# A change to a kernel

A Trainium2 kernel in raw Bass. Each change is traced through the code before it is run; then its result is given, and at the end why.

## The inputs

From the reference program:

~~~python
D_MODEL = 2048
BATCH = 1
SEQ = 512
DEPTH = 2
DEC_BATCH = 8
DEC_SEQ = 8
PAST_LEN = 2048
PAGE_SIZE = 128
D_A = D_MODEL // 2
HD_A = 64
N_Q_A = D_A // HD_A
N_KV_A = 4
GROUP_A = N_Q_A // N_KV_A
WINDOW = 128
D_B = D_MODEL // 2
DK_B = 128
DV_B = 128
H_B = D_B // DV_B
D_QKV_B = 2 * H_B * DK_B + H_B * DV_B
DN_CONV = 4
DN_CHUNK = 64
D_C = D_MODEL
CF_CONV = 31
N_EVEN = (DEPTH + 1) // 2
N_ODD = DEPTH // 2
D_IN_EVEN = N_Q_A * HD_A + 2 * N_KV_A * HD_A + D_A + D_QKV_B + 2 * H_B + D_B
D_IN_ODD = 3 * D_C
EPS = 1e-6
kernel_name = 'hybrid_swa_gdn_conformer_step'
_drawn_inputs = setup_inputs
def setup_inputs(seed: int = 0) -> dict:
    key = jax.random.key(seed)
    ks = jax.random.split(key, 24)
    f32 = jnp.float32
    def nrm(k, shape, scale):
        return jax.random.normal(k, shape, f32) * scale
    buf = min(WINDOW, PAST_LEN)
    dt = jnp.exp(jax.random.uniform(ks[12], (N_EVEN, H_B), f32, math.log(1e-3), math.log(1e-1)))
    return {
        'x_prompt': nrm(ks[0], (BATCH, SEQ, D_MODEL), 1.0),
        'x_sample': nrm(ks[1], (DEC_BATCH, DEC_SEQ, D_MODEL), 1.0),
        'cache_win_k': nrm(ks[2], (N_EVEN, DEC_BATCH, buf, N_KV_A, HD_A), 1.0),
        'cache_win_v': nrm(ks[3], (N_EVEN, DEC_BATCH, buf, N_KV_A, HD_A), 1.0),
        'state_dn': nrm(ks[4], (N_EVEN, DEC_BATCH, H_B, DK_B, DV_B), 0.1),
        'state_dn_conv': nrm(ks[5], (N_EVEN, DEC_BATCH, DN_CONV - 1, D_QKV_B), 1.0),
        'state_cf_conv': nrm(ks[6], (N_ODD, DEC_BATCH, CF_CONV - 1, D_C), 1.0),
        'norm_gain': 1.0 + nrm(ks[7], (DEPTH, D_MODEL), 0.02),
        'w_in_even': nrm(ks[8], (N_EVEN, D_MODEL, D_IN_EVEN), D_MODEL ** -0.5),
        'w_out_even': nrm(ks[9], (N_EVEN, D_A + D_B, D_MODEL), (D_A + D_B) ** -0.5),
        'attn_sinks': nrm(ks[10], (N_EVEN, N_Q_A), 0.5),
        'dn_conv_w': nrm(ks[11], (N_EVEN, DN_CONV, D_QKV_B), DN_CONV ** -0.5),
        'dn_a_log': jnp.log(jax.random.uniform(ks[13], (N_EVEN, H_B), f32, 1.0, 16.0)),
        'dn_dt_bias': dt + jnp.log(-jnp.expm1(-dt)),
        'dn_norm_gain': 1.0 + nrm(ks[14], (N_EVEN, DV_B), 0.02),
        'w_in_odd': nrm(ks[15], (N_ODD, D_MODEL, D_IN_ODD), D_MODEL ** -0.5),
        'w_out_odd': nrm(ks[16], (N_ODD, D_C, D_MODEL), D_C ** -0.5),
        'cf_conv_w': nrm(ks[17], (N_ODD, CF_CONV, D_C), CF_CONV ** -0.5),
        'cf_conv_b': nrm(ks[18], (N_ODD, D_C), 0.02),
        'cf_ln_gain': 1.0 + nrm(ks[19], (N_ODD, D_C), 0.02),
        'cf_ln_bias': nrm(ks[20], (N_ODD, D_C), 0.02),
        'final_norm_gain': 1.0 + nrm(ks[21], (D_MODEL,), 0.02),
    }
def setup_inputs(seed=0):
    import zlib
    import numpy as np
    out = dict(_drawn_inputs(seed))
    spreads = {}
    factors = {'attn_sinks': 32.622,
     'dn_norm_gain': 7.064,
     'cf_conv_b': 4.439,
     'cf_ln_gain': 31.198,
     'cf_ln_bias': 30.246,
     'final_norm_gain': 7.609}
    for name, (base, spread) in spreads.items():
        noise = np.random.default_rng([zlib.crc32(name.encode()), seed]).standard_normal(out[name].shape)
        drawn = base * np.exp(spread * noise) if base else spread * noise
        out[name] = jnp.asarray(drawn.astype(out[name].dtype))
    for name, factor in factors.items():
        out[name] = (out[name] * factor).astype(out[name].dtype)
    return out
~~~

## The kernel

This version passes the check below. Parts that the changes do not touch are left out, as marked.

~~~python
from contextlib import ExitStack
import numpy as np
import concourse.bass as bass
from concourse import mybir
F32 = mybir.dt.float32
F32R = mybir.dt.float32r
ALU = mybir.AluOpType
ACT = mybir.ActivationFunctionType
AX_X = mybir.AxisListType.X
P = 128
D = 2048
KT = D // P
# ... lines 13 to 15 left out
NS = NB * NT
HP, HS = SEQ // 2, NS // 2
HALF = HP + HS
TOK = 2 * HALF
H = 8
W = 128
EPS = 1e-6
# ... lines 23 to 28 left out
N_HEAD, N_KV, N_Q, N_ZA = 1, 1 + 4 * H, 5 + 4 * H, 13 + 4 * H
# ... lines 30 to 32 left out
N_OUT1 = N_Z1 + KT
N_TILES = N_OUT1 + KT
C_ID, C_TRI, C_ONE = 0, 128, 256
# ... lines 36 to 46 left out
P_G0, P_G1, P_GF = 0, 16, 32
# ... lines 48 to 55 left out
N_PARAM = P_SINKS + 1
# ... lines 57 to 59 left out
    def at(self, name, it=0):
# ... lines 61 to 122 left out
def by_slot(order, after):
    plan, last = {}, 0
    for n in order:
        last = max(last, _at[after[n]])
# ... lines 127 to 148 left out
NORM_START, NORM_VG, NORM_LN, NORM_END = 0, 1, 3, 4
SUMS_START, SUMS_VG, SUMS_MEAN, SUMS_LN, SUMS_END = 1, 2, 4, 5, 6
# ... lines 151 to 156 stand in the diff
    return (c // 2) * HALF + (c % 2) * P
def hybrid_step(nc, x, wt, w_ab, const, param, dn_prev, state_in, k_cache, v_cache, cf_prev,
                y, win_k, win_v, dn_out, dnc_out, cf_out, cfs_out, swk_out, swv_out, sdn_out):
    x1_dram = nc.dram_tensor("x1_scratch", (KT, P, TOK), F32, kind="Internal").ap()
    g_dram = nc.dram_tensor("gate_rows", (H, SEQ), F32, kind="Internal").ap()
    with ExitStack() as ctx:
        def sb(name, shape, dt=F32):
            return ctx.enter_context(nc.sbuf_tensor(name, shape, dt))
        def sem(name):
            return ctx.enter_context(nc.semaphore(name))
        act_hi = sb("act_hi", [P, KT, TOK], F32R)
        act_lo = sb("act_lo", [P, KT, TOK], F32R)
        full = sb("full", [P, KT, TOK])
# ... lines 170 to 173 left out
        par = sb("par", [P, N_PARAM])
        small = sb("small", [P, 464])
        arena = sb("arena", [P, 12076])
        acc = ctx.enter_context(nc.psum_tensor("acc", [P, 2, 2, 512], F32))
        gp = ctx.enter_context(nc.psum_tensor("gp", [P, 4, 512], F32))
        ident, tri, ones = cst[:, C_ID:C_ID + P], cst[:, C_TRI:C_TRI + P], cst[:, C_ONE:C_ONE + P]
# ... lines 180 to 186 left out
        def bank4(lo, n=1):
# ... lines 188 to 227 left out
        on = fa[:, 3584:4096].rearrange("p (c t) -> p c t", t=P)
# ... lines 229 to 263 left out
        w_used = sem("w_used")
        acc_free = [sem("acc_free0"), sem("acc_free1")]
        ahi_done, alo_even, alo_odd = sem("ahi_done"), sem("alo_even"), sem("alo_odd")
        scaled, sq_used = sem("scaled"), sem("sq_used")
        sq_done, sq_summed = sem("sq_done"), sem("sq_summed")
        ones_set = sem("ones_set")
        norm_sum, var_ready, root = sem("norm_sum"), sem("var_ready"), sem("root")
        half_done, half_added = sem("half_done"), sem("half_added")
        root_wide, root_out = sem("root_wide"), sem("root_out")
# ... lines 273 to 285 left out
        gated, halved = sem("gated"), sem("halved")
# ... lines 287 to 304 left out
        fin_stored = sem("fin_stored")
# ... lines 306 to 350 left out
        sqb = [arena[:, 0:TOK], arena[:, TOK:2 * TOK]]
        res = [arena[:, 2 * TOK:3 * TOK], arena[:, 3 * TOK:4 * TOK]]
        ssq, rstd = arena[:, 4 * TOK:5 * TOK], arena[:, 5 * TOK:6 * TOK]
        rstd_ps = mean_ps = gp[:, 0:2, 0:HALF]
# ... lines 355 to 359 left out
        prod = [arena[:, o + 8 * TOK + i * SEQ:o + 8 * TOK + (i + 1) * SEQ] for i in range(3)]
        pacc = arena[:, o + 8 * TOK + 3 * SEQ:o + 8 * TOK + 4 * SEQ]
        c_odd = arena[:, o + 8 * TOK + 4 * SEQ:o + 8 * TOK + 4 * SEQ + NS]
        tg = [arena[:, 3 * TOK:4 * TOK], arena[:, o + TOK:o + 2 * TOK]]
        csum = ssq
        ms6, r6, one_col = tiny(6), tiny(6), tiny(1)
# ... lines 366 to 371 stand in the diff
        assert ZRING * TOK <= 6 * TOK + 2 * SEQ
        def acc_of(s):
# ... lines 374 to 379 stand in the diff
            return ap.unsqueeze(1).to_broadcast([ap.shape[0], g, ap.shape[1]])
        @block.sync
        def _(sp):
            def weights(n):
                for half in range(2):
                    sp.wait_ge(wlo_done, 2 * (n - N_HEAD) + half - 1)
                    sp.dma_start(w_raw[:, half, :], wt[n - N_HEAD, :, half * 1024:(half + 1) * 1024]) \
                        .then_inc(raw_in[half], 16)
            def first_weights(half):
                sp.dma_start(w_raw[:, half, :], wt[0, :, half * 1024:(half + 1) * 1024]).then_inc(raw_in[half], 16)
            first_weights(0)
            sp.dma_start(par[:, P_G0:P_G0 + KT], param[:, P_G0:P_G0 + KT]).then_inc(gain_in, 16)
            for i in range(8):
                sp.dma_start(full[:, 2 * i:2 * i + 2, :], x[2 * i:2 * i + 2].rearrange("k p t -> p k t")) \
                    .then_inc(x_in[i], 16)
                if i == 1:
                    sp.dma_start(wab, w_ab.rearrange("p (k c) -> p k c", c=32)).then_inc(wab_in, 16)
                if i == 2:
                    first_weights(1)
                if i == 4:
                    sp.dma_start(par[:, P_G1:N_PARAM], param[:, P_G1:N_PARAM]).then_inc(par_in, 16)
            sp.dma_start(ident, const[:, C_ID:C_ID + P]).then_inc(ident_in, 16)
            weights(N_HEAD + 1)
            sp.dma_start(cst[:, C_TRI:N_CONST], const[:, C_TRI:N_CONST]).then_inc(cst_in, 16)
            sp.dma_start(dnc[:, :, 1:9, :], dn_prev).then_inc(prev_in, 16)
            for n in range(N_HEAD + 2, N_Q):
                weights(n)
            def sampled_state(h):
                if h == 0:
                    sp.wait_ge(dve_h.sem, dve_h.at("y", H - 1))
                    sp.wait_ge(state_out, 16 * H)
                    sp.wait_ge(dnc_stored, 16)
                if h == 2:
                    sp.wait_ge(samp_dve, SD["Xt"])
# ... lines 414 to 422 left out
            for s in sdn_stored:
                sp.wait_ge(s, 16 * (H // 4))
            sp.wait_ge(ys_done, 1)
            sp.dma_start(kc, k_cache.rearrange("r p b t -> p r b t")).then_inc(kc_in, 16)
            sp.dma_start(vc, v_cache.rearrange("p (b d) -> p b d", b=NB)).then_inc(vc_in, 16)
            for n in range(N_ZA + 1, N_OUT0):
                weights(n)
            def out_section(n0, source):
                weights(n0)
                weights(n0 + 1)
                if n0 == N_OUT0:
                    sp.wait_ge(gated, 1)
                    sp.wait_ge(out_small, 16 * n_small)
                    sp.wait_ge(vnew_stored, 32)
                else:
                    sp.wait_ge(acc_free[0], N_VG // 2 + 1 + KT)
                    sp.wait_ge(x1_stored, 16 * X1_STORES)
                for j in range(2):
                    sp.dma_start(res[j], source[j]).then_inc(res_in[j], 16)
                for i in range(0, KT // 2 - 1):
                    for j in range(2):
                        weights(2 * i + (n0 + 2 + j))
                        sp.wait_ge(acc_free[1 - j], i + ((n0 + j) // 2 + 1))
                        sp.dma_start(res[j], source[2 * i + 2 + j]).then_inc(res_in[j], 16)
            out_section(N_OUT0, x)
            for i in range(0, KT // 2):
                for b in range(2):
                    weights(4 * i + (N_VG + 2 * b))
                    weights(4 * i + (N_VG + 2 * b + 1))
                    sp.wait_ge(u_free[b], i + 1)
                    sp.dma_start(u_s[b][:, :, 0:CP], cf_prev[2 * i + b]).then_inc(uprev_in[b], 16)
            for n in range(N_Z1, N_OUT1):
                weights(n)
            out_section(N_OUT1, x1_dram)
# ... lines 457 to 463 stand in the diff
        def _(pe):
            def proj(m, s, e, frees_act=False):
# ... lines 466 to 468 left out
                if e == 0 and not (isinstance(m, int) and m == 0):
                    pe.wait_ge(acc_free[s], m)
                for k in (2 * e, 2 * e + 1):
                    wk = slice(k * P, (k + 1) * P)
# ... lines 473 to 476 left out
                if e % 4 == 3:
                    ins.then_inc(w_used, 1)
# ... lines 479 to 483 left out
            def first_tile(n, turn):
                m, s = n // 2, n % 2
                pe.wait_ge(wlo_done, 4 * m + 2 * s)
                pe.wait_ge(acc_free[s], m)
                order = split_order(turn)
                for step in range(KT + LOW_LAG[turn]):
                    for low, pos in ((False, step), (True, step - LOW_LAG[turn])):
# ... lines 491 to 493 left out
                        wk = slice(k * P, (k + 1) * P)
                        if low:
                            pe.wait_ge((alo_even, alo_odd)[k % 2], LO_BASE[turn] + pos // 2 + 1)
                        else:
                            pe.wait_ge(ahi_done, HI_BASE[turn] + pos + 1)
                        for j, (w, a) in enumerate([(w_hi, act_lo)] if low else [(w_hi, act_hi), (w_lo, act_hi)]):
                            for i in range(2):
                                ins = pe.matmul(acc[:, s, i, 0:HALF], w[:, s, wk], a[:, k, i * HALF:(i + 1) * HALF],
                                                start=(not low and pos == 0 and j == 0), stop=(low and pos == KT - 1))
                ins.then_inc(w_used, 2)
            def sum_channels(source):
                for i in range(2):
# ... lines 506 to 530 stand in the diff
                    if a == 0 and k % 8 == 0:
                        pe.wait_ge(wlo_done, 2 * (n - N_HEAD) + k // 8 + 1)
                    if a == 0 and k == 0:
# ... lines 534 to 540 stand in the diff
                    if a == 0 and k == KT - 1:
                        ins.then_inc(half_done, 1)
                    for at, step in between:
                        if at == k:
                            step()
            def half_part(turn, n, a, low, between=()):
                m, s = n // 2, n % 2
                for k in range(KT):
                    wk = slice(k * P, (k + 1) * P)
                    if low:
# ... lines 551 to 553 left out
                        if a == 1 and k % 8 == 7:
                            ins.then_inc(w_used, 1)
                    else:
                        if a == 0 and k % 8 == 0:
                            pe.wait_ge(wlo_done, 2 * (n - N_HEAD) + k // 8 + 1)
                        if a == 0 and k == 0 and m:
                            pe.wait_ge(acc_free[s], m)
# ... lines 561 to 579 left out
            def start_tile():
                lag = LOW_LAG[0]
                for step in range(KT + lag):
                    if step < KT:
                        k = step
                        wk = slice(k * P, (k + 1) * P)
# ... lines 586 to 595 left out
                    if k >= 0:
                        wk = slice(k * P, (k + 1) * P)
                        pe.wait_ge((alo_even, alo_odd)[k % 2], k // 2 + 1)
                        for i in range(2):
                            ins = pe.matmul(acc[:, 1, i, 0:HALF], w_hi[:, 1, wk], act_lo[:, k, token_half(i)],
                                            start=False, stop=(k == KT - 1))
                    if step < KT and step % 4 == 3:
                        gate_columns(step // 4)
                ins.then_inc(w_used, 2)
# ... lines 605 to 615 stand in the diff
                pe.wait_ge(ab_out, 1)
                pe.wait_ge(cst_in, 16)
# ... lines 618 to 636 left out
            def head_step(it, kb, name):
# ... lines 638 to 660 left out
                    pe.wait_ge(dve_h.sem, dve_h.at("X" if l == FIRST else f"X{l - 1}", it))
# ... lines 662 to 688 left out
                    pe.wait_ge(dve_h.sem, dve_h.at("on", it))
# ... lines 690 to 703 left out
                elif name[0] == "u":
                    c = int(name[1])
                    pe.wait_ge(dve_h.sem, dve_h.at(f"X{LEVELS - 1}" if c == 0 else f"r{c}", it))
# ... lines 707 to 709 left out
            def head_unit(hp, it=None, kb=0):
                for ti in range(4):
                    for e in range(8):
                        proj(2 * hp + (1 + ti) // 2, (1 + ti) % 2, e)
                        if 8 * ti + e == 0 and not (isinstance(it, int) and it == 0):
# ... lines 715 to 717 left out
            for ti in (2, 3):
                for e in range(8):
# ... lines 720 to 726 stand in the diff
                head_unit(2 * i + 2, 2 * i + 1, 1)
                head_unit(2 * i + 3, 2 * i + 2, 0)
            head_unit(8, 7, 1)
            def samp_step(name, g=None):
                pair = lambda g: slice(2 * g, 2 * g + 2)
                col = lambda g: slice(g * P, (g + 1) * P)
                head_rows = [slice(i * NS, (i + 1) * NS) for i in range(2)]
# ... lines 734 to 903 left out
            def out_section(n0, turn):
# ... lines 905 to 908 left out
                norm = NORM_VG if turn == 1 else NORM_END
# ... lines 910 to 933 left out
            channel_sums(ssq, True, False)
            pe.wait_ge(ln_sq, KT)
            channel_sums(sqb[1], False, True).then_inc(norm_sum, 1)
            tile_of((N_Z1 + 6) // 2, (N_Z1 + 6) % 2)
            spread_roots(NORM_LN)
            for i in range((N_Z1 + 7) // 2, N_OUT1 // 2):
                tile_of(i, 0)
                tile_of(i, 1)
# ... lines 942 to 955 stand in the diff
            def next_split(m, s, e):
                if e in (0, 4):
                    split_hi(m + s, 1 - s, e // 4)
            def tile_done(m, s):
                act.wait_ge(w_used, 4 * m + (2 * s + 2))
            def act_split(turn, first=0, last=KT):
                for k in split_order(turn)[first:last]:
# ... lines 963 to 965 left out
                    else:
                        act.wait_ge(gated, 2 if k == 7 else 1)
                    if e % 4 == 3:
                        act.wait_ge(w_used, 2 * (N_OUT0 if turn == 1 else N_OUT1) - 1 + half)
# ... lines 970 to 972 left out
            def half_split(turn, a, first, last):
                for k in range(first, last):
                    act.wait_ge(scaled, SCALED[turn] + KT * a + k + 1)
                    copy(act_hi[:, k, token_half(a)], full[:, k, token_half(a)]).then_inc(ahi_done, 1)
            def start_hi(k):
                act.wait_ge(x_in[k // 2], 16)
                copy(act_hi[:, k, :], full[:, k, :], par[:, P_G0 + k:P_G0 + k + 1]).then_inc(ahi_done, 1)
            def start_square(k):
                if k >= 8:
                    act.wait_ge(sq_used, k - 7)
                act.activation(sq_start[k % 8], full[:, k, :], ACT.Square).then_inc(sq_done, 1)
            split_hi(0, 1, 0)
            act.wait_ge(gain_in, 16)
            for k in range(KT):
                start_hi(k)
                if k == 6:
# ... lines 989 to 997 stand in the diff
            copy(halves(ab_t[:, SEQ:TOK]), gp[:, 2:4, HP:HALF]).then_inc(ab_copied, 1)
            def head_act(it, kb, name):
                if name in ("ksq", "qsq"):
                    act.wait_ge(pe_h.sem, pe_h.at("kv_tok", it))
                    bank, lo = (0, 0) if name == "ksq" else (3, 4)
                    for c in range(NC):
                        ins = act.activation(kq_sq[:, lo + c, :], gp[:, bank, c * P:(c + 1) * P], ACT.Square,
                                             accum_out=kqsum[:, lo + c:lo + c + 1])
# ... lines 1006 to 1034 left out
            def z_gate(hp):
                act.wait_ge(acc_free[0], 2 * hp + 3)
# ... lines 1037 to 1049 left out
            for ti in range(1, 4):
                for e in range(8):
                    next_split((1 + ti) // 2, (1 + ti) % 2, e)
                    if ti == 2 and e == 4:
                        act.wait_ge(prep, 1)
                        act.activation(sp_e, xm, ACT.Exp).then_inc(act_t.sem, 1)
                        act.activation(tb, ab_tok[:, :, 8:16], ACT.Tanh, scale=0.5)
# ... lines 1057 to 1063 stand in the diff
                        act.activation(gates[:, :, KEK:KEL + 1, :], gates[:, :, KEK:KEL + 1, :], ACT.Exp) \
                           .then_inc(prep_act, 1)
                    if e == 6:
# ... lines 1067 to 1092 left out
            def att_exp(u):
                c = (u // 2) % 4
                lo = 0 if c else P
# ... lines 1096 to 1169 left out
            act.wait_ge(acc_free[1 - n % 2], (n - 1) // 2 + 1)
            act.activation(halves(za_t), acc_of(n % 2), ACT.Tanh, scale=0.5).then_inc(z_tanh, 1)
            def out_section(n0, turn):
                def post(j, jp, first=False):
                    if isinstance(j, int):
                        act.wait_ge(acc_free[(n0 + j) % 2], (n0 + j) // 2 + 1)
                    if not first:
                        act.wait_ge(sq_summed, SUM_BASE[turn] + j - 1)
                    act.activation(sqb[jp], full[:, j, :], ACT.Square).then_inc(sq_done, 1)
# ... lines 1179 to 1188 left out
                for i in range(0, KT // 2 - 2):
                    for b in range(2):
                        n = n0 + 3 + b
                        for half in range(2):
                            split_hi(i + (n + 1) // 2, (n + 1) % 2, half)
                        act.wait_ge(acc_free[1 - b], i + ((n0 + 2 + b) // 2 + 1))
                        post(2 * i + 2 + b, b)
                post_half(n0, turn, KT - 2, 0)
                post_half(n0, turn, KT - 1, 0)
            def post_half(n0, turn, j, a):
                if a == 0:
                    act.wait_ge(half_added, 2 * (turn // 2) + j - (KT - 3))
# ... lines 1201 to 1207 stand in the diff
            out_section(N_OUT0, 1)
            half_split(2, 0, 0, 4)
            post_half(N_OUT0, 1, KT - 2, 1)
            split_hi(N_VG // 2, N_VG % 2, 0)
            half_split(2, 0, 4, 8)
            split_hi(N_VG // 2, N_VG % 2, 1)
            half_split(2, 0, 8, 12)
            split_hi((N_VG + 1) // 2, (N_VG + 1) % 2, 0)
# ... lines 1216 to 1219 left out
            def gate(m, s, j, b, first=False):
                act.wait_ge(w_used, 4 * m + (2 * s + 2))
                if not first:
                    act.wait_ge(acc_free[0], j + N_VG // 2)
                act.activation(halves(tg[b]), acc_of(s), ACT.Sigmoid).then_inc(acc_free[1], 1)
            def taps(j, b, part):
                act.wait_ge(acc_free[0], j + (N_VG // 2 + 2))
# ... lines 1227 to 1260 left out
            def affine(k):
# ... lines 1262 to 1267 left out
                act.activation(sqb[k % 2], full[:, k, :], ACT.Tanh).then_inc(ln_tanh, 1)
            for t in range(KT + 1):
# ... lines 1270 to 1281 left out
                for k in LN_SQ.get(t, ()):
# ... lines 1283 to 1285 left out
                    act.activation(sqb[k % 2], full[:, k, :], ACT.Square).then_inc(ln_sq, 1)
# ... lines 1287 to 1295 left out
            out_section(N_OUT1, 3)
            post_half(N_OUT1, 3, KT - 2, 1)
# ... lines 1298 to 1304 stand in the diff
            def order(ins):
                dve_t.inc(ins)
            def fence():
                dve.wait_ge(dve_t.sem, dve_t.now())
            def tt(out, a, b, op):
                return dve.tensor_tensor(out, a, b, op)
            def stt(out, a, scalar, b, op0, op1):
                return dve.scalar_tensor_tensor(out=out, in0=a, scalar=scalar, in1=b, op0=op0, op1=op1)
            def ts(out, a, s0_, s1_=None, op0=ALU.mult, op1=None):
                if s1_ is None:
                    return dve.tensor_scalar(out, a, s0_, None, op0)
                return dve.tensor_scalar(out, a, s0_, s1_, op0, op1)
# ... lines 1317 to 1327 left out
            def token_norm(norm, sums):
                dve.wait_ge(norm_sum, sums)
                sums_ps = gp[:, 0, HALF:HALF + 6] if norm == NORM_START else gp[:, 3, 0:6]
                ts(ms6, sums_ps, 1.0 / D, EPS, MUL, ADD).then_inc(var_ready, 1)
                dve.wait_ge(root, norm + 1)
# ... lines 1333 to 1345 stand in the diff
                tt(act_lo[:, k, th], full[:, k, th], act_hi[:, k, th].bitcast(F32), SUB).then_inc(alo_even, 1)
            def start_lo(k):
                dve.wait_ge(ahi_done, k + 1)
                stt(act_lo[:, k, :], full[:, k, :], par[:, P_G0 + k:P_G0 + k + 1], act_hi[:, k, :].bitcast(F32), MUL,
# ... lines 1350 to 1362 left out
            tt(wab, wab, per_row(par[:, P_G0:P_G0 + KT], 32), MUL).then_inc(wab_scaled, 1)
# ... lines 1364 to 1378 left out
            ts(lb, par[:, P_LNB:P_LNB + KT], 0.5).then_inc(halved, 1)
# ... lines 1380 to 1382 left out
            def scaled_gates():
# ... lines 1384 to 1423 left out
            def gate_inputs():
# ... lines 1425 to 1434 left out
            def gate_scalars():
# ... lines 1436 to 1443 left out
            def gate_factors():
# ... lines 1445 to 1455 left out
            def gate_minus():
# ... lines 1457 to 1511 left out
            def head_dve(it, kb, name):
# ... lines 1513 to 1544 left out
                    dve.wait_ge(dve_h.sem, dve_h.at("mc", it))
# ... lines 1546 to 1557 left out
                elif name[0] == "X":
# ... lines 1559 to 1561 left out
                    if l < LEVELS - 1:
                        part = half_blocks(x_d.rearrange("p c t -> p (c t)"), l, 0)
                        ins = tt(part, part, half_blocks(gp[:, 2, 0:NC * HP2], l, 0), SUB)
                        if l not in IN_BLOCKS:
                            b_ = 1 << l
                            for h_ in diagonal:
                                part = xt[h_, :, h_][:, :, b_:2 * b_]
# ... lines 1569 to 1603 left out
                else:
                    pe_at("o_chan")
                    dve.wait_ge(z_put, it + 1)
                    dst = halves(full[:, 8 + it, :])[:, :, 0:HP]
                    ins = stt(dst, gp[:, 0, :].rearrange("p (a t) -> p a t", a=2), dng, dst, MUL, MUL)
                ins.then_inc(dve_h.sem, 1)
            def head_unit(hp, it=None, kb=0, convs=True):
                for ti in range(0 if hp else 1, 4):
                    for e in range(8):
# ... lines 1613 to 1621 left out
                        elif (ti, e) in GATE_STEPS:
                            GATE_STEPS[ti, e]()
# ... lines 1624 to 1627 left out
                                evacuate_kv(ti - 1)
                        if convs and ti and 2 <= e <= 5:
                            conv_tap(hp, 1 - kb, ti - 1, e - 2)
# ... lines 1631 to 1637 stand in the diff
                head_unit(2 * i + 2, 2 * i + 1, 1)
                head_unit(2 * i + 3, 2 * i + 2, 0)
            head_unit(8, 7, 1, convs=False)
            head_dve(H - 1, 1, "y")
            def samp_dve_step(name):
# ... lines 1643 to 1645 left out
                wide = lambda s_: by_pair(2)[:, :, s_ * NS:(s_ + 1) * NS]
# ... lines 1647 to 1708 left out
            def samp_out():
                dve.wait_ge(samp_pe, SPE["o_chan"])
                for a_ in range(2):
                    dst = full[:, 8:16, a_ * HALF + HP:(a_ + 1) * HALF]
# ... lines 1713 to 1715 left out
            def att_bias(u):
                r, c, jj = u // 8, (u // 2) % 4, u % 2
                lo = 0 if c else P
# ... lines 1719 to 1733 left out
            def att_probs(u):
                lo = 0 if (u // 2) % 4 else P
# ... lines 1736 to 1742 left out
            def za_product(i):
                n = N_ZA + i
                dve.wait_ge(z_tanh, H + i + 1)
                order(stt(halves(za_t), halves(za_t), 1.0, acc_of(n % 2), ADD, MUL))
                dve.wait_ge(attn_out, 8 * (i // 4 + 1))
                fence()
                dst = halves(full[:, i, :])[:, :, 0:HP]
                stt(dst, halves(za_t)[:, :, 0:HP], 0.5, dst, MUL, MUL)
                dve.tensor_copy(zs_samp[:, i], halves(za_t)[:, :, HP:HALF]).then_inc(acc_free[n % 2], 1)
# ... lines 1752 to 1784 left out
            def gate_samples(first, last):
                for a_ in range(2):
                    dst = full[:, first:last, a_ * HALF + HP:(a_ + 1) * HALF]
                    ins = stt(dst, zs_samp[:, first:last, a_, :], 0.5, dst, MUL, MUL)
                return ins
            own = lambda n_: dve.wait_ge(sa_dve, SAD[n_])
            for t in range(16):
                n = N_Q + t
                for e in range(8):
# ... lines 1794 to 1812 left out
                    if e == 4 and t > 8:
                        za_product(t - 9)
                        if t == 15:
                            own("out1")
                            for n_ in (N_ZA + 5, N_ZA + 6):
                                dve.wait_ge(acc_free[n_ % 2], n_ // 2 + 1)
                            gate_samples(0, 7).then_inc(gated, 1)
                    next_split(n // 2, n % 2, e)
            for pos in range(0, 11, 2):
# ... lines 1822 to 1830 stand in the diff
                    dve.wait_ge(res_in[jp], 16 * rnd + (16 if turn == 1 else 16 + 8 * KT))
                    tt(halves(full[:, j, :]), acc_of(s), halves(res[jp]), ADD).then_inc(acc_free[s], 1)
                for k in split_order(turn)[12 if turn == 1 else 10::2]:
                    act_lo_even(turn, k)
                for half in range(2):
                    split_lo((n0 + 1) // 2, (n0 + 1) % 2, half)
# ... lines 1837 to 1843 left out
                for i in range(0, KT // 2 - 2):
                    for b in range(2):
                        n = n0 + 3 + b
                        add_residual(i + (n - 1) // 2, (n - 1) % 2, 2 * i + 2 + b, b, i + 1)
                        for half in range(2):
                            split_lo(i + (n + 1) // 2, (n + 1) % 2, half)
# ... lines 1850 to 1862 stand in the diff
            half_roots(NORM_VG, 0)
            dve.wait_ge(x1_stored, 16 * KT)
            dve.wait_ge(root_out, NORM_VG + 1)
# ... lines 1866 to 1884 left out
            dve.wait_ge(root_out, NORM_VG + 2)
# ... lines 1886 to 1903 left out
            def conv_taps(j, b, rnd, taps):
                for k in taps:
                    wk = cfw[:, j, k:k + 1]
# ... lines 1907 to 2019 left out
        def _(pool):
# ... lines 2021 to 2024 left out
            def tt(out, a, b, op=ALU.mult):
                return pool.tensor_tensor(out, a, b, op)
# ... lines 2027 to 2031 left out
            def act_lo_odd(turn):
                for pos, k in list(enumerate(split_order(turn)))[1::2]:
                    pool.wait_ge(ahi_done, HI_BASE[turn] + pos + 1)
# ... lines 2035 to 2037 left out
            pool.memset(mhalf[:, 0:8], -0.5).then_inc(acc_free[0], 1)
            pool.memset(mhalf[:, 8:16], -0.5).then_inc(w_used, 2)
            order(pool.memset(eps_p2, EPS * P * P))
            def inverse_root(norm, cols=slice(0, 6)):
                pool.wait_ge(var_ready, norm + 1)
                tt(r6[:, cols], ms6[:, cols], mh[:, cols], ALU.pow).then_inc(root, 1)
            def half_lo_odd(turn, a, first, last):
                th = token_half(a)
                for k in range(first, last, 2):
# ... lines 2047 to 2053 stand in the diff
            fence()
            inverse_root(NORM_START)
            order(pool.memset(cin_p[:, 0:3], 0.0))
# ... lines 2057 to 2059 left out
            dnw = par[:, P_DNW:P_DNW + 12 * H].rearrange("p (h t) -> p h t", h=H)
# ... lines 2061 to 2069 left out
            def take_last(hp, j):
                m, s = 2 * hp + (1 + j) // 2, (1 + j) % 2
                pool.wait_ge(acc_free[s], m + 1)
# ... lines 2073 to 2075 left out
            def head_pool(it, name):
                own = lambda n: pool.wait_ge(pool_h.sem, pool_h.at(n, it))
                dv = lambda n: pool.wait_ge(dve_h.sem, dve_h.at(n, it))
# ... lines 2079 to 2097 left out
                    ins = tt(bp, bn, nrm[:, 0:4])
                elif name == "B":
                    dv("Mt")
# ... lines 2101 to 2107 stand in the diff
                    ins = tt(mtl[l % 2], mt, per_group(cst[:, lo:lo + P], 4))
                elif name == "f1":
                    own("qnrm")
# ... lines 2111 to 2232 left out
            pool.wait_ge(acc_free[(N_Q + 7) % 2], (N_Q + 7) // 2 + 1)
# ... lines 2234 to 2242 left out
            def out_section(turn):
                act_lo_odd(turn)
                base, summed = SQ_BASE[turn], SUM_BASE[turn]
                for j in range(2):
                    pool.wait_ge(sq_done, base + j + 1)
                    if j == 0:
                        pool.tensor_copy(ssq, sqb[0]).then_inc(sq_summed, 1)
                    else:
                        pool.wait_ge(sq_summed, summed + 1)
                        tt(ssq, ssq, sqb[1], ALU.add).then_inc(sq_summed, 1)
                for i in range(0, KT // 2 - 2):
                    for b in range(2):
                        pool.wait_ge(sq_done, 2 * i + (base + 3 + b))
                        pool.wait_ge(sq_summed, 2 * i + (summed + 2 + b))
                        tt(ssq, ssq, sqb[b], ALU.add).then_inc(sq_summed, 1)
# ... lines 2258 to 2262 left out
                inverse_root(NORM_VG if turn == 1 else NORM_END, slice(0, 3))
                if turn == 1:
                    half_lo_odd(2, 0, 1, 3)
# ... lines 2266 to 2272 stand in the diff
            out_section(1)
            def conv_tile(j, b, rnd):
                pool.wait_ge(acc_free[0], j + (N_VG // 2 + 2))
# ... lines 2276 to 2289 left out
            def sum_tile(j, source, ready):
                pool.wait_ge(ready, j + 1)
                if isinstance(j, int) and j == 0:
                    return pool.tensor_copy(csum, source).then_inc(c_summed, 1)
                pool.wait_ge(c_summed, j)
                tt(csum, csum, source, ALU.add).then_inc(c_summed, 1)
            conv_tile(0, 0, 0)
            conv_tile(1, 1, 0)
            pool.wait_ge(scaled, SCALED_END)
# ... lines 2299 to 2304 left out
            pool.wait_ge(norm_sum, SUMS_MEAN)
# ... lines 2306 to 2424 left out
~~~

## The check

Each version is built for the chip and then run in the instruction-level simulator with its race detector on. The run must end, and the outputs must be finite and agree with the reference within bounds. A version can fail by a data race, a semaphore race, a deadlock, NaN or inf, wrong values, a read of memory that it has not written, or a refusal by the build. The simulator fills memory that was never written with NaN and refuses most reads of bytes that still belong to an earlier tile.

## Change 1, to the kernel above

~~~diff
--- before.py
+++ after.py
@@ -151,6 +151,7 @@
 SCALED = (0, 0, 0)
 SCALED_END = 2 * KT
 X1_STORES = KT + 2
+LAST_SPLIT = 320
 def split_order(turn):
     return [*range(6), *range(8, KT), 6, 7] if turn == 1 else list(range(KT))
 def blk(c):
@@ -366,6 +367,8 @@
         r6_wide = arena[:, 4 * TOK:4 * TOK + 6 * P].rearrange("p (c t) -> p c t", t=P)
         NORM_CHUNKS = [a * HALF + o_ for a in range(2) for o_ in (0, P, HALF - P)]
         HALF_CHUNKS = (range(0, 3), range(3, 6))
+        LAST_NORM_CHUNKS = [0, P, LAST_SPLIT - P, LAST_SPLIT, TOK - P]
+        LAST_CHUNKS = (range(0, 3), range(3, 5))
         r6_half = [arena[:, i * TOK:i * TOK + 3 * P].rearrange("p (c t) -> p c t", t=P) for i in (5, 4)]
         HALF_ROOTS = [r6_half[0][:, c, :] for c in range(3)] + [r6_half[1][:, c, :] for c in range(3)]
         zring = [arena[:, o + (2 + i) * TOK:o + (3 + i) * TOK] for i in range(ZRING)]
@@ -374,6 +377,10 @@
             return acc[:, s, :, 0:HALF]
         def token_half(a):
             return slice(a * HALF, (a + 1) * HALF)
+        def part(a, last):
+            return (slice(0, LAST_SPLIT), slice(LAST_SPLIT, TOK))[a] if last else token_half(a)
+        def part_width(a, last):
+            return (LAST_SPLIT, TOK - LAST_SPLIT)[a] if last else HALF
         def per_row(ap, n):
             return ap.unsqueeze(2).to_broadcast([ap.shape[0], ap.shape[1], n])
         def per_group(ap, g):
@@ -457,7 +464,7 @@
             for a, first, step in ((0, 0, 1), (1, 1, 2)):
                 for k in range(first, KT, step):
                     sp.wait_ge(scaled, SCALED_END + KT * a + k + 1)
-                    sp.dma_start(y[k][:, token_half(a)], full[:, k, token_half(a)]).then_inc(fin_stored, 16)
+                    sp.dma_start(y[k][:, part(a, True)], full[:, k, part(a, True)]).then_inc(fin_stored, 16)
             for s, v in finals:
                 sp.wait_ge(s, v)
         @block.tensor
@@ -506,25 +513,29 @@
                     ins = pe.matmul(gp[:, i, 0:HALF], ones, source[:, i * HALF:(i + 1) * HALF],
                                     start=True, stop=True)
                 ins.then_inc(norm_sum, 1)
-            def channel_sums(source, start, stop, chunks=range(6), sums=gp[:, 3, :]):
+            def channel_sums(source, start, stop, chunks=range(6), sums=gp[:, 3, :], last=False):
                 for c in chunks:
-                    lo = NORM_CHUNKS[c]
+                    lo = (LAST_NORM_CHUNKS if last else NORM_CHUNKS)[c]
                     ins = pe.matmul(sums[:, c:c + 1], source[:, lo:lo + P], one_col, start=(start and c == chunks[0]),
                                     stop=(stop and c == chunks[-1]))
                 return ins
             def spread_roots(norm, chunks=range(6)):
                 pe.wait_ge(root_wide, norm + 1)
+                last = norm >= NORM_END
                 for c in chunks:
-                    lo = NORM_CHUNKS[c]
+                    a = int(c >= 3)
+                    lo = (LAST_NORM_CHUNKS if last else NORM_CHUNKS)[c] - part(a, last).start
                     wide = r6_wide[:, c, :] if len(chunks) == 6 else HALF_ROOTS[c]
-                    ins = pe.matmul(gp[:, lo // HALF, lo % HALF:lo % HALF + P], wide, ident,
+                    ins = pe.matmul(gp[:, a, lo:lo + P], wide, ident,
                                     start=True, stop=True)
                 ins.then_inc(root_out, 1)
             def half_sums(turn, a):
                 pe.wait_ge(sq_summed, SUM_BASE[turn] + KT - 1 + a)
-                channel_sums(ssq, True, False, HALF_CHUNKS[a])
+                last = turn == 3
+                chunks = (LAST_CHUNKS if last else HALF_CHUNKS)[a]
+                channel_sums(ssq, True, False, chunks, last=last)
                 pe.wait_ge(sq_done, SQ_BASE[turn] + KT + 2 * a)
-                channel_sums(sqb[1], False, True, HALF_CHUNKS[a]).then_inc(norm_sum, 1)
+                channel_sums(sqb[1], False, True, chunks, last=last).then_inc(norm_sum, 1)
             def half_tile(n, a, between=()):
                 m, s = n // 2, n % 2
                 for k in range(KT):
@@ -534,7 +545,8 @@
                         pe.wait_ge(acc_free[s], m)
                     wk = slice(k * P, (k + 1) * P)
                     for j, (w, x_) in enumerate(((w_hi, act_hi), (w_hi, act_lo), (w_lo, act_hi))):
-                        ins = pe.matmul(acc[:, s, a, 0:HALF], w[:, s, wk], x_[:, k, token_half(a)],
+                        ins = pe.matmul(acc[:, s, a, 0:part_width(a, n >= N_OUT1)], w[:, s, wk],
+                                        x_[:, k, part(a, n >= N_OUT1)],
                                         start=(k == 0 and j == 0), stop=(k == KT - 1 and j == 2))
                     if a == 1 and k % 8 == 7:
                         ins.then_inc(w_used, 1)
@@ -605,11 +617,11 @@
             start_tile()
             for e in range(8):
                 proj(1, 0, e)
-                if e == 3:
+                if e == 4:
                     pe.wait_ge(ones_set, 1)
                     pe.wait_ge(sq_used, KT)
                     channel_sums(ssq_start, True, True, range(6), gp[:, 0, HALF:]).then_inc(norm_sum, 1)
-                if e == 5:
+                if e == 6:
                     pe.wait_ge(ident_in, 16)
                     spread_roots(NORM_START)
             def gates_by_token():
@@ -720,7 +732,7 @@
                     proj((1 + ti) // 2, (1 + ti) % 2, e)
                     if (ti, e) == (2, 2):
                         gates_by_token()
-                    if (ti, e) == (2, 7):
+                    if (ti, e) == (3, 1):
                         gate_sums()
             head_unit(1, 0, 0)
             for i in range(0, 3):
@@ -942,14 +954,14 @@
             tile_of(N_OUT1 // 2, 0, frees_act=True)
             out_section(N_OUT1, 3)
             half_sums(3, 1)
-            spread_roots(NORM_END + 1, HALF_CHUNKS[1])
+            spread_roots(NORM_END + 1, LAST_CHUNKS[1])
         @block.scalar
         def _(act):
             def copy(out, in_, scale=1.0):
                 return act.activation(out, in_, ACT.Copy, scale=scale)
             def split_hi(m, s, half):
                 act.wait_ge(raw_in[half], 32 * m + 16 * s)
-                if not (isinstance(m, int) and m == 0):
+                if 2 * m + s > N_HEAD + 1:
                     act.wait_ge(w_used, 4 * m + (2 * s - 3 + half))
                 hs_ = slice(half * 1024, (half + 1) * 1024)
                 copy(w_hi[:, s, hs_], w_raw[:, half, :]).then_inc(whi_done, 1)
@@ -989,9 +1001,10 @@
                     split_hi(0, 1, 1)
                 if k > 6:
                     start_square(k - 7)
-                if k in (13, 15):
-                    split_hi(1, 0, (k - 13) // 2)
-            for k in range(KT - 7, KT):
+            split_hi(1, 0, 0)
+            start_square(KT - 7)
+            split_hi(1, 0, 1)
+            for k in range(KT - 6, KT):
                 start_square(k)
             act.wait_ge(gate_cols, 1)
             copy(halves(ab_t[:, 0:SEQ]), gp[:, 2:4, 0:HP])
@@ -1057,7 +1070,7 @@
                         act.activation(ea, par[:, P_ALOG:P_ALOG + 8], ACT.Exp)
                         act.wait_ge(act_t.sem, 1)
                         act.activation(sp_e, sp_e, ACT.Ln, bias=1.0).then_inc(prep_act, 1)
-                    if ti == 3 and e == 2:
+                    if ti == 3 and e == 3:
                         act.wait_ge(prep, 3)
                         act.activation(egl_s, egl_s, ACT.Exp)
                         act.activation(gates[:, :, KEG, :], gates[:, :, KEG, :], ACT.Exp)
@@ -1201,7 +1214,7 @@
                     act.wait_ge(sq_summed, SUM_BASE[turn] + j - 1)
                 else:
                     act.wait_ge(acc_free[(n0 + j) % 2], (n0 + j) // 2 + 1)
-                th = token_half(a)
+                th = part(a, turn == 3)
                 act.activation(sqb[j % 2][:, th], full[:, j, th], ACT.Square).then_inc(sq_done, 1)
                 if turn == 1:
                     act.dma_start(x1_dram[j][:, th], full[:, j, th]).then_inc(x1_stored, 16)
@@ -1298,7 +1311,7 @@
             post_half(N_OUT1, 3, KT - 1, 1)
             for k in range(0, KT, 2):
                 act.wait_ge(scaled, SCALED_END + KT + k + 1)
-                act.dma_start(y[k][:, token_half(1)], full[:, k, token_half(1)]).then_inc(fin_stored, 16)
+                act.dma_start(y[k][:, part(1, True)], full[:, k, part(1, True)]).then_inc(fin_stored, 16)
             act.wait_ge(fin_stored, 32 * KT)
         @block.vector
         def _(dve):
@@ -1333,13 +1346,16 @@
                 dve.tensor_copy(r6_wide, per_row(r6, P)).then_inc(root_wide, 1)
             def half_variance(norm, sums, a):
                 dve.wait_ge(norm_sum, sums)
-                ts(ms6[:, 3 * a:3 * a + 3], gp[:, 3, 3 * a:3 * a + 3], 1.0 / D, EPS, MUL, ADD).then_inc(var_ready, 1)
+                n_ = len(LAST_CHUNKS[a]) if norm >= NORM_END else 3
+                ts(ms6[:, 3 * a:3 * a + n_], gp[:, 3, 3 * a:3 * a + n_], 1.0 / D, EPS, MUL, ADD).then_inc(var_ready, 1)
             def half_roots(norm, a):
                 dve.wait_ge(root, norm + 1)
-                dve.tensor_copy(r6_half[a], per_row(r6[:, 3 * a:3 * a + 3], P)).then_inc(root_wide, 1)
+                n_ = len(LAST_CHUNKS[a]) if norm >= NORM_END else 3
+                dve.tensor_copy(r6_half[a][:, 0:n_, :], per_row(r6[:, 3 * a:3 * a + n_], P)).then_inc(root_wide, 1)
             def half_scale(gain, a, k):
-                dst = full[:, k, token_half(a)]
-                stt(dst, dst, par[:, gain + k:gain + k + 1], rstd_ps[:, a, :], MUL, MUL).then_inc(scaled, 1)
+                last = gain == P_GF
+                dst = full[:, k, part(a, last)]
+                stt(dst, dst, par[:, gain + k:gain + k + 1], gp[:, a, 0:part_width(a, last)], MUL, MUL).then_inc(scaled, 1)
             def half_lo_even(turn, a, k):
                 th = token_half(a)
                 dve.wait_ge(ahi_done, HI_BASE[turn] + KT * a + k + 1)
@@ -1631,7 +1647,7 @@
                         if convs and ti and e == 7:
                             silu(hp, 1 - kb, ti - 1)
                         next_split(2 * hp + (1 + ti) // 2, (1 + ti) % 2, e)
-            GATE_STEPS = {(1, 1): scaled_gates, (2, 3): gate_inputs, (2, 6): gate_scalars, (3, 0): gate_factors, (3, 3): gate_minus}
+            GATE_STEPS = {(1, 1): scaled_gates, (2, 3): gate_inputs, (2, 6): gate_scalars, (3, 1): gate_factors, (3, 5): gate_minus}
             head_unit(0, kb=1)
             head_unit(1, 0, 0)
             for i in range(0, 3):
@@ -1822,9 +1838,10 @@
                 act_lo_even(1, split_order(1)[pos])
                 if pos == 4:
                     za_scale(7)
-            za_product(7)
-            dve.wait_ge(acc_free[(N_ZA + 7) % 2], (N_ZA + 7) // 2 + 1)
-            gate_samples(7, 8).then_inc(gated, 1)
+                if pos == 6:
+                    za_product(7)
+                    dve.wait_ge(acc_free[(N_ZA + 7) % 2], (N_ZA + 7) // 2 + 1)
+                    gate_samples(7, 8).then_inc(gated, 1)
             def out_section(n0, turn):
                 def add_residual(m, s, j, jp, rnd):
                     dve.wait_ge(w_used, 4 * m + (2 * s + 2))
@@ -1850,13 +1867,13 @@
                 add_half(n0, turn, KT - 2, 0)
                 add_half(n0, turn, KT - 1, 0)
             def add_half(n0, turn, j, a):
-                n, th = n0 + j, token_half(a)
+                n, th = n0 + j, part(a, turn == 3)
                 if a == 0:
                     dve.wait_ge(half_done, 2 * (turn // 2) + j - (KT - 3))
                     dve.wait_ge(res_in[j % 2], 8 * KT * (1 + turn // 2))
                 else:
                     dve.wait_ge(w_used, 2 * n + 2)
-                tt(full[:, j, th], acc[:, n % 2, a, 0:HALF], res[j % 2][:, th], ADD) \
+                tt(full[:, j, th], acc[:, n % 2, a, 0:part_width(a, turn == 3)], res[j % 2][:, th], ADD) \
                     .then_inc(half_added if a == 0 else acc_free[n % 2], 1)
             out_section(N_OUT0, 1)
             half_variance(NORM_VG, SUMS_VG, 0)
@@ -2047,7 +2064,7 @@
                     pool.wait_ge(ahi_done, HI_BASE[turn] + KT * a + k + 1)
                     tt(act_lo[:, k, th], full[:, k, th], act_hi[:, k, th].bitcast(F32), ALU.subtract).then_inc(alo_odd, 1)
             def sum_half(turn, a):
-                th = token_half(a)
+                th = part(a, turn == 3)
                 pool.wait_ge(sq_done, SQ_BASE[turn] + KT - 1 + 2 * a)
                 pool.wait_ge(sq_summed, SUM_BASE[turn] + KT - 2 + a)
                 tt(ssq[:, th], ssq[:, th], sqb[0][:, th], ALU.add).then_inc(sq_summed, 1)
@@ -2101,7 +2118,7 @@
                     ins = tt(mtl[0], mt, per_group(cst[:, C_BLK:C_BLK + P], 4))
                 elif name[0] == "L":
                     l = int(name[1])
-                    dv("Mt" if l == 3 else "mc")
+                    dv("Mt" if l == 3 else "X")
                     if l >= FIRST + 2:
                         pool.wait_ge(pe_h.sem, pe_h.at(f"a{l - 2}", it))
                     lo = C_LVL + (l - FIRST) * P
@@ -2266,7 +2283,7 @@
                 sum_half(turn, 1)
                 if turn == 1:
                     half_lo_odd(2, 0, 3, 11)
-                inverse_root(NORM_VG + 1 if turn == 1 else NORM_END + 1, slice(3, 6))
+                inverse_root(NORM_VG + 1 if turn == 1 else NORM_END + 1, slice(3, 6 if turn == 1 else 5))
                 if turn == 1:
                     half_lo_odd(2, 0, 11, KT)
                     half_lo_odd(2, 1, 1, KT)
~~~

### Trace

1. Hunks in order.
- Constants: `LAST_SPLIT`, `LAST_NORM_CHUNKS`, `LAST_CHUNKS`, `part`, `part_width`. No storage is added.
- SP and Act final `y` stores: columns of `full`, `fin_stored`.
- PE `channel_sums`, `spread_roots`, `half_sums`, `half_tile`: `gp` banks 0, 1, 3, `acc` widths, `ssq`, `sqb[1]`.
- PE tile 2: sums move from e 3 to 4, roots from 5 to 6. `gate_sums` moves from (2,7) to (3,1).
- Act `split_hi`: the `w_used` condition. The tile 2 splits move behind `start_hi`. The gate exponentials move from e 2 to 3. `post_half` columns.
- DVE: `half_variance`, `half_roots`, `half_scale`, `add_half`, two GATE_STEPS keys, `za_product(7)` with its `gated` increment.
- Pool: `sum_half` columns, the `L` step's wait, the second `inverse_root` slice.

2. Sizes. NS=64, HP=256, HS=32, HALF=288, TOK=576. `part(0,True)` is 0:320 and `part(1,True)` is 320:576, widths 320 and 256. They are disjoint and cover 576 columns. Each `acc` and `gp` bank holds 512 fp32, so 320 fits one bank. The Trainium skill limits one matmul output to one bank, and that holds.

3. Last normalisation, chunks. `LAST_NORM_CHUNKS` is [0,128,192,320,448]. Chunks 0 to 2 read 0:128, 128:256 and 192:320. Chunks 3 and 4 read 320:448 and 448:576. Does any chunk read columns that are not summed yet? Half 0 needs `ssq` 0:320 and `sqb[1]` 0:320; `sum_half(3,0)` and `post_half(..,0)` both use `part(0,True)`. Half 1 uses 320:576 in both. The chunk sets match the written columns exactly.

4. Sums and roots. Half 1 writes `gp[:,3,3:5]`; `half_variance` with `norm >= NORM_END` (4 or 5) takes n_=2 and reads 3:5; Pool's `slice(3, 6 if turn == 1 else 5)` produces r6 3:5; `half_roots` copies two groups into `r6_half[1]`; `spread_roots` uses `HALF_ROOTS[3]` and `[4]`. Column 5, which is not written in this turn, is never read. For turn 1, norms are 1 and 2, so three columns stay.

5. `spread_roots` targets. Last, a=0: `gp[:,0]` at 0, 128, 192, covering 0:320. Last, a=1: starts 0 and 128 in bank 1, covering 0:256. `half_scale` reads exactly `gp[:, a, 0:320]` or `0:256`. For the ordinary norms, chunk 5 has lo = 288+160 = 448, minus 288 gives 160 in bank 1, the same as `lo % HALF` before. `NORM_LN` is 3, so `last` is false and six chunks stay. The overlap 192:256 is written twice with the same token's value and start=True, harmlessly.

6. Could PE's half 1 roots hit the bank DVE reads for half 0 scaling? Half 1 targets bank 1, half 0 scaling reads bank 0. The wider columns 288:320 of bank 0 coincide with the start-norm sums at `gp[:, 0, HALF:HALF + 6]`, which are used only for `NORM_START`, long before.

7. `half_tile`. `n >= N_OUT1` selects the new split for the last section only; the out section of turn 1 has smaller n. a=0 writes `acc[:, s, 0, 0:320]` from `part(0)`, a=1 writes `acc[:, s, 1, 0:256]`. `add_half` with turn 3 reads the same widths and `res[..][:, th]`. Half 0 waits `half_done`, raised after the k=15 matmul; half 1 waits `w_used, 2*n+2`. `res` was loaded whole under `res_in`. Squares of half 0 wait `half_added`; those of half 1 take `acc_free`. Matching columns throughout.

8. Storing. SP stores part 0 for all k and part 1 for odd k; Act stores part 1 for even k. `scaled` counts are unchanged, since each `half_scale` is still one increment per (a,k). Total 16·(16+8+8)=512 equals `32 * KT`.

9. `split_hi` condition. Tile 2 (m=1, s=0) formerly waited `w_used` 1 and 2. Pool's `mhalf` memset gives `.then_inc(w_used, 2)` as a stand-in for the absent tile 0, so slot 0 of `w_hi` has no earlier matmul reader. `start_tile` uses slot 1. Tile 3 waits 3 and 4, so it needs Pool's 2 and PE's 2. The dropped wait protected no printed access.

10. New Act order. Formerly split (1,0,0) came after square 6 and (1,0,1) after square 8. Now they come after squares 8 and 9, which need `sq_used` 1 and 2. The raw data need `wlo_done` 1 and 2 from tile 1, whose hi halves Act issues much earlier (by k=6). Could a consumer of squares 0 and 1 sit behind tile 2's lo split? The `sq_used` producer is left out, so the order cannot be checked; formerly the second split already followed a `sq_used` 1 wait.

11. Tile 2's sums. e=4 covers k=8,9, the second weight half, so `channel_sums` now also follows tile 2's second lo split. A DVE `token_norm(NORM_START)` placed ahead of that split would block. Its place and the split's are left out. Act's second split needs only `sq_used` 2, and squares 10 to 15 follow it, so `sq_used, KT` shows no printed cycle. The sums stay before the roots.

12. Gates. PE (3,1) precedes DVE `gate_factors` (3,1), Act (3,3) waits `prep` 3, DVE `gate_minus` (3,5). Does a cycle arise through splits? PE at (3,1) uses tile 4, whose splits were issued at ti=2. Act's (3,0) split of tile 5 needs `w_used` 7, met by tile 3's first half. DVE's e=4 lo split needs Act's (3,4) split, which follows `prep` 3 raised at DVE (3,1), earlier than e=4. The relative order of the gate steps among themselves stays that of the former version. Whether an earlier branch shadows the `elif` is left out.

13. `za_product(7)` at pos 6. The loop runs pos 0,2,...,10; `za_scale(7)` is issued at pos 4, before it. It needs `z_tanh` 16, `attn_out` 16, and tile 52 in `acc`; Act's last tanh precedes its `out_section`. Positions 8 and 10 are k=10 and 12, for which Act waits `gated` 1 only. `gated` 2 is required for k=7, last in the split order. `gate_samples(7,8)` still follows the `acc_free[0]` wait for 27 and the earlier `own("out1")`. The move opens no cycle.

14. Pool `L`. The wait changes from `mc` to `X` for l other than 3. PE also takes `at("X" if l == FIRST ...)`, so the name exists. X must not need a later `L`; PE's product for FIRST follows X, so `L` of higher levels feeds only later steps. A later DVE step waits `mc` itself before the X branches, which suggests X lies after `mc` and so gives a stronger wait, though the order table is left out.

15. Weighing. The riskiest new access is DVE's wider read `gp[:, a, 0:part_width(a, last)]`, closed by the root matmuls covering 0:320 and 0:256 exactly. What remains is a possible blocking order around tile 2's splits in unprinted lines. No printed line yields a failure, so the forecast is a pass.

Verdict before the run: it passes the check (chance of passing: 80 in 100).

### Result

The version failed with a semaphore race.

~~~text
SemaphoreRace: PE (I-998) increments semaphore 128:w_used from 4 to 5 and is not ordered after Activation (I-16131)'s wait for it >= 3, which can be met by Pool (I-23458) (incremented it to 2) and also by this update: on hardware the wait may pass after either.
~~~

## Trying a fix

Activation's wait for w_used >= 3 is `split_hi` of tile 3, half 0: 4*1 + 2*1 - 3 + 0. It counts Pool's `mhalf` stand-in of 2 and `start_tile`'s 2. PE's 4 to 5 is `proj(1, 0, 3)`. It follows PE's own 2, but no longer Pool's: without Pool's increment, 2 + 1 also meets 3. Formerly Act waited for 1 and 2 before tile 2's splits, which PE needs; the condition `2 * m + s > N_HEAD + 1` dropped both waits. Restoring it is unsafe: the splits now follow every `start_hi`, so `start_tile`'s increment could itself meet the wait for 1. PE needs an order behind Pool before its first increment. A PE wait for 2 ahead of `start_tile` supplies it, and also covers tile 3's wait for 4.

~~~diff
--- before.py
+++ after.py
@@ -615,4 +615,5 @@
                         gate_columns(step // 4)
                 ins.then_inc(w_used, 2)
+            pe.wait_ge(w_used, 2)
             start_tile()
             for e in range(8):
~~~

Only Pool can meet PE's new wait, since PE has raised `w_used` nowhere before it. All PE increments then follow Pool's, so the waits for 3 and 4 have one possible history. No count changes. Pool's memset has no printed wait before it, which makes a deadlock unlikely. The remaining risk is a second fault behind this one, in the moved gates, the Pool `L` step or the unequal halves. Chance of passing: 77 in 100.

The patched version passed the check.

The run confirms that ordering PE's increments behind Pool's closes the race, and the check reported no second fault behind it; the patched version was not run on a chip. The patch cures the fault, as PE's new wait can be met by Pool alone. It gives up PE's freedom to start tile 1 before Pool's second `mhalf` memset. A PE wait for 4 directly after `start_tile()` would likely do too, but was not run. The order is therefore needed only ahead of PE's 4 to 5, not before PE's first increment, as the try put it.

## Why change 1 failed

The rule is the simulator's: an increment that a wait did not count, and that could stand in for one that it counted, must be ordered after that wait, or after the increments that it counted. Before the change, Act's wait for 1 stood at k = 13, ahead of `start_hi(14)`, which tile 1 needs, so only Pool could meet it. On a chip, by the arithmetic, the race would likely do no harm (not run): a total of 3 always includes `start_tile`'s 2.

The trace in hindsight. Step 9 went wrong. It says "Tile 3 waits 3 and 4, so it needs Pool's 2 and PE's 2" and "The dropped wait protected no printed access." The second sentence is right about data in `w_hi`. But the step assumed that a wait guards only memory, and it never asked which increments could meet tile 3's first wait once Pool's was unordered.

Three printed lines would have shown it: Pool's `.then_inc(w_used, 2)`, the `ins.then_inc(w_used, 2)` that ends `start_tile`, and PE's `ins.then_inc(w_used, 1)` at `e % 4 == 3`. The step's "needs Pool's 2" is therefore false of tile 3's first wait, the one for 3.

Step 15 then ranked a PSUM read as the riskiest place and left this semaphore out. Its "No printed line yields a failure" is false for the same reason.

The patched version passed with every other part of the change in place, the wider PSUM read and the Pool `L` wait included.

To carry over. When a change drops a wait because its data hazard is gone, check whether that wait also ordered one engine's increment before another's on the same semaphore. For the next wait on it, list every set of increments that reaches the threshold.
